# A change to a kernel

A Trainium2 kernel in raw Bass. Each change is traced through the code before it is run; then its result is given, and at the end why.

## The inputs

From the reference program:

~~~python
D_MODEL = 1024
BATCH = 1
SEQ = 1024
DEPTH = 1
N_META = 16
HG_HEADS = 8
HG_DK = 128
HG_DV = D_MODEL // HG_HEADS
HG_KWIDTH = HG_HEADS * HG_DK
HG_VWIDTH = HG_HEADS * HG_DV
CHUNK = 64
SUB = 16
POOL_WINDOWS = (2, 4, 8, 16)
POOL_GROUPS = len(POOL_WINDOWS)
POOL_WIDTH = D_MODEL
POOL_GDIM = POOL_WIDTH // POOL_GROUPS
EPS = 1e-6
IN_SIZES = (HG_KWIDTH, HG_KWIDTH, HG_VWIDTH, HG_VWIDTH, POOL_WIDTH, POOL_WIDTH, D_MODEL, D_MODEL)
IN_COLS = sum(IN_SIZES)
kernel_name = 'hybrid_hgrn2_pool_block'
_drawn_inputs = setup_inputs
def setup_inputs(seed: int = 0) -> dict:
    key = jax.random.key(seed)
    ks = jax.random.split(key, 13)
    nrm = jax.random.normal
    d = D_MODEL
    f32 = jnp.float32
    return {
        'x': nrm(ks[0], (BATCH, SEQ, d), f32),
        'meta_tokens': nrm(ks[1], (N_META, d), f32),
        'norm_w': 1.0 + 0.02 * nrm(ks[2], (DEPTH, d), f32),
        'w_in': nrm(ks[3], (DEPTH, d, IN_COLS), f32) * d ** -0.5,
        'b_in': 0.01 * nrm(ks[4], (DEPTH, IN_COLS), f32),
        'lb_logits': 0.1 * nrm(ks[5], (DEPTH + 1, HG_KWIDTH), f32),
        'hg_norm_w': 1.0 + 0.02 * nrm(ks[6], (DEPTH, HG_VWIDTH), f32),
        'pool_w': nrm(ks[7], (DEPTH, POOL_GROUPS, POOL_GDIM, POOL_GDIM), f32) * POOL_GDIM ** -0.5,
        'pool_scale': 1.0 + 0.02 * nrm(ks[8], (DEPTH, POOL_WIDTH), f32),
        'w_down_hg': nrm(ks[9], (DEPTH, HG_VWIDTH, d), f32) * HG_VWIDTH ** -0.5,
        'w_down_pool': nrm(ks[10], (DEPTH, POOL_WIDTH, d), f32) * POOL_WIDTH ** -0.5,
        'w_out': nrm(ks[11], (DEPTH, d, d), f32) * d ** -0.5,
        'final_norm_w': 1.0 + 0.02 * nrm(ks[12], (d,), f32),
    }
def setup_inputs(seed=0):
    import zlib
    import numpy as np
    out = dict(_drawn_inputs(seed))
    spreads = {}
    factors = {'meta_tokens': 4.583,
     'norm_w': 3.662,
     'b_in': 6.119,
     'hg_norm_w': 8.0,
     'pool_scale': 8.0,
     'final_norm_w': 2.89}
    for name, (base, spread) in spreads.items():
        noise = np.random.default_rng([zlib.crc32(name.encode()), seed]).standard_normal(out[name].shape)
        drawn = base * np.exp(spread * noise) if base else spread * noise
        out[name] = jnp.asarray(drawn.astype(out[name].dtype))
    for name, factor in factors.items():
        out[name] = (out[name] * factor).astype(out[name].dtype)
    return out
~~~

## The kernel

This version passes the check below. Parts that the changes do not touch are left out, as marked.

~~~python
from contextlib import ExitStack
import concourse.bass as bass
from concourse import mybir
ALU = mybir.AluOpType
ACT = mybir.ActivationFunctionType
AX = mybir.AxisListType
F32 = mybir.dt.float32
F32R = mybir.dt.float32r
U8 = mybir.dt.uint8
P = 128
D = 1024
NK = D // P
# ... lines 13 to 16 left out
CHUNKS = SEQ // P
LEVELS = 7
STEPS = 6
HALF = 512
# ... lines 21 to 25 left out
S1, S2, S3, S4 = range(4)
SUM_OF = {2: S2, 3: S1, 4: S3, 5: S4}
R_B11, R_B21, R_V6, R_V5, R_V7, R_B22, R_V4 = range(7)
SUM_MADE = {S1: 1, S3: 2, S2: 3, S4: 4}
EARLY = 2
EARLY_SUMS = [(p, s) for p in range(EARLY) for s in (S1, S2, S4)]
RING = 4
# ... lines 33 to 46 left out
PAIRS = pair_table()
N_PAIRS = len(PAIRS)
P_POOL, P_MM, P_MH, P_DH, P_DP = 18, 26, 28, 32, 36
LAST = N_PAIRS - 1
OUT = N_PAIRS
OUT_PAIRS = range(OUT, OUT + 4)
FINAL = OUT + 3
LATE = (OUT, OUT + 1)
# ... lines 55 to 58 left out
ORDER += [(p, i) for i in (0, 1, 5, 3, 2, 4, 6) for p in LATE]
ORDER += [(OUT + 2, i) for i in range(PRODUCTS)]
ORDER += [(FINAL, i) for i in (0, 1, 2, 3, 5, 4, 6)]
POS = {key: n for n, key in enumerate(ORDER)}
# ... lines 63 to 74 stand in the diff
META_AT = {p: n for n, p in enumerate(META_PAIRS)}
META_IN = {p: 1 if p >= 18 else 0 for p in META_PAIRS}
QUARTERS = ((0, 0), (1, 1), (0, 1), (1, 0))
SPILLED = [(p, x) for p in range(N_PAIRS) for x in range(4) if PAIRS[p][1 + QUARTERS[x][0]][0] in (MP, MH)]
# ... lines 79 to 81 left out
SQUARES = [(p, n, t) for n, t in ((0, 0), (0, 1), (1, 1), (1, 0)) for p in LATE]
SQUARES += [(OUT + 2, n, t) for n, t in QUARTERS]
SQUARES += [(FINAL, 0, 0), (FINAL, 0, 1), (FINAL, 1, 1), (FINAL, 1, 0)]
SQUARED = {key: n + 1 for n, key in enumerate(SQUARES)}
ROWS = [(p, n) for n in range(2) for p in LATE] + [(p, n) for p in (OUT + 2, FINAL) for n in range(2)]
# ... lines 87 to 115 left out
def hybrid_block(nc, x, meta, norm_w, wstream, pool_w, b_in, lb_logits, hg_norm_w, pool_scale, final_norm_w, out):
    names = ExitStack()
    with names:
        sem_names = [
# ... lines 120 to 133 left out
            "out_b12_loaded", "out_b12_negated", "out_v5_added", "out_v7_added", "out_loaded0", "out_loaded1", "out_loaded2", "out_loaded3", "out_loaded4", "out_loaded5",
            "out_loaded6", "out_sum_made",
            "g_loaded0", "g_loaded1", "part_made", "part_stored0", "part_stored1", "part_stored2", "part_stored3",
            "sp_loaded0", "sp_loaded1", "sp_loaded2", "m_made",
            "fnw_loaded", "xr_loaded", "z_done", "z_squared",
            "res_added00", "res_added01", "res_added10", "res_added11", "res_added20", "res_added21", "res_added30",
            "res_added31", "z_mean", "z_rstd", "z_left_mean", "z_root",
            "z_weighted", "row_left_done", "row_right_done", "left_stored0", "left_stored1", "right_stored0",
            "right_stored1",
        ]
        S = {n: names.enter_context(nc.semaphore(n)) for n in sem_names}
        tokens = x
        here = [16512]
        def at(name, shape, dtype, offset=None):
            size = 4 if dtype != U8 else 1
            for n in shape[1:]:
                size *= n
            if offset is None:
                offset = here[0]
                here[0] += (size + 31) // 32 * 32
            assert offset + size <= 229368, (name, offset + size)
            return nc.alloc_sbuf_tensor_at(name, shape, dtype, offset=offset)
# ... lines 156 to 161 left out
        o_ms = at("o_ms", [P, CHUNKS], F32)
        o_rs = at("o_rs", [P, CHUNKS], F32)
        minus_half = at("minus_half", [P, 16], F32)
        ident = at("ident", [P, P], F32)
# ... lines 166 to 176 left out
        raws = at("raws", [P, RAWS, D], F32)
# ... lines 178 to 213 left out
        xsq = at("xsq", [P, D], F32, scratch - 8192)
        xin = [at(f"xin{n}", [P, D], F32, (scratch, scratch + 4096, scratch + 8192, fg_at, scratch - 4096)[n])
               for n in range(5)]
        raw_early = at("raw_early", [P, D], F32, vt_at)
        b12_whole = at("b12_whole", [P, KH, HALF], F32, R_AT + R_V7 * 16384)
        sums_early = [at(f"sum_early{n}", [P, HALF], F32, scratch + 4160 + 2048 * n) for n in range(4)]
        nw = at("nw", [P, D], F32, scratch + 12288)
        hrow = at("hrow", [P, 2, D], F32, scratch + 16384)
# ... lines 222 to 245 left out
        side = work + 5 * 8192
        zu = [at(f"zu{n}", [P, HALF], F32, work + 1536 + 2048 * n) for n in range(4)]
        zq = [at(f"zq{n}", [P, HALF], F32, side + 2048 * n) for n in range(4)]
        gate_in = [at(f"gate_in{n}", [P, HALF], F32, side + 8192 + 2048 * n) for n in range(2)]
        sp_in = [at(f"sp_in{n}", [P, HALF], F32, side - 8192 + 2048 * n) for n in range(3)]
        pt_in = [at(f"pt_in{n}", [P, HALF], F32, side + (-2048, 8192, 10240)[n]) for n in range(3)]
        mm = at("mm", [P, NK, SEQ], F32, work)
        m = [mm[:, n, :] for n in range(NK)]
        b12_out = at("b12_out", [P, KH, HALF], F32, side)
        out_sums = [at(f"out_sum{n}", [P, HALF], F32, ring_at + RING * 4096 + 2048 * n) for n in range(4)]
# ... lines 256 to 268 stand in the diff
                (FINAL, 0, 0): right_of(6), (FINAL, 0, 1): right_of(7),
                (FINAL, 1, 1): behind(0), (FINAL, 1, 0): behind(1)}
        z = {key: at(f"z{key[0]}{key[1]}{key[2]}", [P, HALF], F32, place) for key, place in z_at.items()}
        xr_at = {(1, 0): behind(2), (1, 1): behind(3), (0, 0): behind(4), (0, 1): behind(5)}
# ... lines 273 to 275 left out
        z_rs = at("z_rs", [P, CHUNKS], F32, work + 53248 + 96)
        z_left = at("z_left", [P, CHUNKS], F32, work + 53248 + 128)
        z_root = at("z_root", [P, CHUNKS], F32, work + 53248 + 160)
        z_part = at("z_part", [P, CHUNKS], F32, work + 53248 + 192)
        acc = [names.enter_context(nc.psum_tensor(f"acc{n}", [P, HALF], F32)) for n in range(4)]
        levels = names.enter_context(nc.psum_tensor("levels", [P, 2, HALF], F32))
# ... lines 282 to 287 stand in the diff
        a_dram = nc.dram_tensor("a_spill", [NK, 2, P, HALF], F32, kind="Internal").ap()
        c_dram = nc.dram_tensor("c_spill", [NK, 2, P, HALF], F32, kind="Internal").ap()
        gate_dram = {MP: nc.dram_tensor("smp_spill", [NK, 2, P, HALF], F32, kind="Internal").ap(),
# ... lines 291 to 304 left out
        left_stored = (S["left_stored0"], S["left_stored1"])
        right_stored = (S["right_stored0"], S["right_stored1"])
# ... lines 307 to 323 left out
        def sum_made(p, s):
            if p >= OUT:
                return sums_before(p) + (S3, S1, S2, S4).index(s) + 1
# ... lines 327 to 338 left out
        def bank_of(p, i):
            if p == 1 and i in (3, 5):
                return lev
            if p in (OUT + 1, FINAL) and i in (1, 3, 5):
                return misc[0] if i == 1 else lev
            return acc[p % 2] if i in (0, 2, 4, 6) else acc[2] if i == 1 else acc[3]
        def quarter(p, n, t):
# ... lines 346 to 348 left out
            s, sm = slice(t * HALF, (t + 1) * HALF), slice(META + t * HALF, META + (t + 1) * HALF)
# ... lines 350 to 368 left out
        def turned(p, n):
            bank = misc[0] if p == 0 else acc[(p + 1) % 2]
# ... lines 371 to 373 left out
        def bias_of(p, n):
            if p >= OUT:
                return None
            mat, blk = PAIRS[p][1 + n]
            return None if isinstance(mat, str) else bias[:, blk, mat:mat + 1]
# ... lines 379 to 425 left out
        def _(sp):
            def load_raw(b):
                if b >= RAWS:
                    p, n = divmod(b - RAWS, 2)
                    sp.wait_ge(S["sums_made"], sums_before(max(p + 1, EARLY)))
                    sp.wait_ge(S["w_lo"], POS[p, 6 if n else 1] + 1)
                    if p in META_AT:
                        sp.wait_ge(S["meta_mm"], META_AT[p] + 1)
                sp.dma_start(raw[b % RAWS][:, :], wstream[b]).then_inc(raw_loaded[b % RAWS], 16)
            def load_x(i):
                if i >= 5:
                    sp.wait_ge(S["h_row"], 5 if i == 8 else i - 4)
                sp.dma_start(xin[xin_slot(i)][:, :], tokens[(i - 1) * P:i * P, :]).then_inc(x_loaded[xin_slot(i)], 16)
            sp.dma_start(xin[0][0:META, :], meta[:, :]).then_inc(x_loaded[0], 16)
# ... lines 440 to 449 left out
            sp.dma_start(raw_early[:, :], wstream[3]).then_inc(S["early_loaded"], 16)
            load_x(8)
            def begin_third(p):
                if p:
                    sp.wait_ge(S["h_row"], 8)
                sp.dma_start((sums_early if p else sums)[S3][:, :], wstream[2 * p + 1][:, 0:HALF]) \
# ... lines 456 to 458 left out
            def load_gate(u):
                n, t = QUARTERS[u % 4]
                after(sp, S["part_made"], u - 1)
                sp.wait_ge(spill_stored[u % 4], 16 * STORES_OF[P_MH + u // 4, u % 4])
                sp.dma_start(gate_in[u % 2][:, :], gate_dram[MH][2 * (u // 4) + n, t]).then_inc(g_loaded[u % 2], 16)
            def load_merge(u):
                n, t = QUARTERS[u % 4]
                if u == 0:
                    sp.wait_ge(S["r_lo"], 7 + R_V5 + 1)
                elif u == 1:
                    sp.wait_ge(S["part_made"], 16)
                sp.wait_ge(part_stored[u % 4], 16 * (u // 4 + 1))
                after(sp, S["m_made"], u - 2)
                blk = 2 * (u // 4) + n
                sp.dma_start(sp_in[u % 3][:, :], gate_dram[MP][blk, t]).then_inc(sp_loaded[u % 3], 16)
                sp.dma_start(pt_in[u % 3][:, :], part_dram[blk, t]).then_inc(sp_loaded[u % 3], 16)
            def out_operand(dst, h, n):
                b = 2 * N_PAIRS + 4 * n + 2 * h
                return sp.dma_start(dst.rearrange("p (b k) c -> p b (k c)", b=2), wstream[b:b + 2].rearrange("b p c -> p b c"))
            def load_slot(slot):
                h, n = ((0, 0), (1, 0), (1, 1), (0, 0), (1, 1), (1, 1), (1, 0))[slot]
                sp.wait_ge(S["mm_done"], POS[LAST, slot] + 1)
                out_operand(r_lo_f[slot][:, :, :], h, n).then_inc(out_loaded[slot], 16)
            for b in range(3, 2 * N_PAIRS):
# ... lines 483 to 487 left out
                if n == 1 and P_DH <= p:
                    for u in range(1 if gate_first else 0, 4):
                        if p < P_DP:
                            load_gate(4 * (p - P_DH) + u)
                        else:
                            load_merge(4 * (p - P_DP) + u)
                if n == 1 and p == P_DP + 1:
                    for x in range(4):
                        sp.wait_ge(part_stored[x], 64)
                    out_operand(b12_out[:, :, :], 0, 1).then_inc(S["out_b12_loaded"], 16)
            load_merge(12)
            load_merge(13)
# ... lines 500 to 509 stand in the diff
                    for k in range(2):
                        sp.wait_ge(left_stored[k], 32)
                        sp.wait_ge(right_stored[k], 32)
                    for r, c in ((0, 0), (0, 1), (1, 1), (1, 0)):
                        rows = out_block(FINAL, r)
                        sp.dma_start(xr[r, c][:, :], tokens[rows * P:(rows + 1) * P, c * HALF:(c + 1) * HALF]) \
# ... lines 516 to 522 stand in the diff
        @block.gpsimd
        def _(pool):
            steps = Steps(pool, S["pool_step"])
            steps.mark(pool.memset(ident[:, :], 0.0))
# ... lines 527 to 533 left out
            pool.affine_select(out=ident[:, :], in_=ident[:, :], compare_op=ALU.not_equal, fill=1.0, base=0,
# ... lines 535 to 555 left out
            def spread_masks():
# ... lines 557 to 559 left out
                for g in range(GROUPS):
                    rows = slice(g * GROUP, (g + 1) * GROUP)
# ... lines 562 to 564 left out
            def make_third(p):
                pool.wait_ge(third_begun[p], 16)
                pool.dma_start((sums_early if p else sums)[S3][:, :], wstream[2 * p][:, 0:HALF], accum_op=ALU.add) \
# ... lines 568 to 601 left out
            def o_rstd(r):
                pool.wait_ge(S["o_mean"], r + 1)
                pool.tensor_tensor(o_rs[:, :], o_ms[:, :], minus_half[:, 0:CHUNKS], ALU.pow).then_inc(S["o_rstd"], 1)
# ... lines 605 to 609 left out
            def store_spill(p, x):
                n, t = QUARTERS[x]
                mat, blk = PAIRS[p][1 + n]
# ... lines 613 to 617 left out
                pool.dma_start(gate_dram[mat][blk, t], quarter(p, n, t)).then_inc(spill_stored[x], 16)
# ... lines 619 to 655 left out
            def z_rstd(n):
                pool.wait_ge(S["z_mean"], n + 1)
                pool.tensor_tensor(z_rs[:, n:n + 1], z_ms[:, n:n + 1], minus_half[:, 0:1], ALU.pow) \
                    .then_inc(S["z_rstd"], 1)
            def add_negated(slot, added):
                pool.wait_ge(out_loaded[slot], 16)
                pool.wait_ge(S["out_b12_negated"], 1)
                pool.dma_start(r_lo_f[slot][:, :, :], b12_out[:, :, :], accum_op=ALU.add).then_inc(added, 16)
            add_negated(3, S["out_v5_added"])
            add_negated(5, S["out_v7_added"])
            residual(OUT, 0, 0)
            residual(OUT + 1, 0, 0)
            pool.wait_ge(S["out_v5_added"], 16)
            pool.wait_ge(S["out_v7_added"], 16)
            pool.dma_start(fnw[:, :], final_norm_w[0:1, :].to_broadcast([P, D])).then_inc(S["fnw_loaded"], 16)
# ... lines 671 to 678 stand in the diff
            z_rstd(2)
            z_rstd(3)
            for n, t in QUARTERS:
                residual(OUT + 2, n, t)
            z_rstd(4)
            z_rstd(5)
        @block.scalar
        def _(act):
            steps = Steps(act, S["act_step"])
            act.dma_start(nw[:, :], norm_w[0:1, :].to_broadcast([P, D])).then_inc(S["norm_row_loaded"], 16)
            act.dma_start(logits[:, :, :], lb_logits[:, :, :]).then_inc(S["logits_loaded"], 16)
            def high(o):
                p, i = ORDER[o]
                if i in SUM_OF:
                    if p < EARLY and i == 4:
                        act.wait_ge(third_made[p], 16)
                    else:
                        act.wait_ge(S["sums_made"], sum_made(p, SUM_OF[i]))
                elif p >= OUT:
                    act.wait_ge(S["m_made"], m_count(p, 0 if i == 0 else 1))
                else:
                    n = 1 if i == 6 else 0
                    act.wait_ge(raw_loaded[(2 * p + n) % RAWS], raw_count(p, n))
                after(act, S["mm_done"], o - RING + 1)
                act.activation(high_of(o), operand(o), ACT.Copy).then_inc(S["w_hi"], 1)
# ... lines 704 to 717 left out
            def first_tile(i):
                act.wait_ge(S["h_tr"], i + 1)
                lower, upper = banks_of(i, P)
                c = slice((i - 1) * P, i * P)
# ... lines 722 to 724 left out
            def second_tile(i):
                act.wait_ge(S["h_tr"], i + 1)
                lower, upper = banks_of(i, P)
                c = slice((i - 5) * P, (i - 4) * P)
# ... lines 729 to 731 left out
            def v6_high(n):
                c = slice(n * 2 * P, (n + 1) * 2 * P)
                act.wait_ge(S["v6_made"], n + 1)
                act.activation(r_hi[R_V6][:, :, c], v6_whole[:, :, c], ACT.Copy).then_inc(S["v6_hi"], 1)
            def v5_high(n):
                c = slice(n * 2 * P, (n + 1) * 2 * P)
                act.wait_ge(S["v5_made"], 2 * n + 2)
                act.activation(r_hi[R_V5][:, :, c], r_lo_f[R_V6][:, :, c], ACT.Copy).then_inc(S["v5_hi"], 1)
            def v7_high(n):
                c = slice(n * 2 * P, (n + 1) * 2 * P)
                act.wait_ge(S["v7_made"], n + 1)
                act.activation(r_hi[R_V7][:, :, c], r_lo_f[R_V7][:, :, c], ACT.Copy).then_inc(S["v7_hi"], 1)
            def v4_high(n):
                c = slice(n * 2 * P, (n + 1) * 2 * P)
# ... lines 746 to 764 left out
            def copy_late_fifth(p):
                act.wait_ge(S["mm_done"], POS[p, 5] + 1)
                leave(fifth_of(p)[:, :], bank_of(p, 5)[:, :], None).then_inc(S["copied"], 1)
# ... lines 768 to 775 left out
            def last_quarter(p):
# ... lines 777 to 823 left out
                else:
                    if p == OUT:
                        act.wait_ge(S["m_made"], 16)
# ... lines 827 to 864 left out
            def during(p, i):
                if i == 0:
                    extra(p - 1, 2)
                    last_quarter(p - 1)
                elif i == 1:
                    copy_first(p)
                    if p in META_AT and META_IN[p] == 0:
                        meta_copy(p)
                elif i == 2 and p in META_AT and META_IN[p] == 1:
                    meta_copy(p)
                elif i == 3:
                    copy_second(p)
                    extra(p, 0)
                elif i == 4:
                    copy_fifth(p)
                elif i == 5 and p in META_AT:
                    meta_place(p, 0)
                elif i == 6:
                    extra(p, 1)
                    if p in META_AT:
                        meta_place(p, 1)
                if POS[p, i] + 3 < N_PROD:
                    high(POS[p, i] + 3)
# ... lines 888 to 907 left out
            def gates(j):
                one = slice(j, j + 1)
# ... lines 910 to 1014 left out
            for j in range(1, HEADS + 1):
                p, q, r = fv(j), qg(j), j - 1
                if r:
                    prepare_even(r)
                    prepare_odd(r)
                    for i in range(4):
                        during(p, i)
                during(p, 4)
                copy_v(r)
                during(p, 5)
                during(p, 6)
                for i in range(5):
                    during(q, i)
# ... lines 1028 to 1033 left out
                during(q, 5)
                gate_sigmoid(r, q)
                during(q, 6)
# ... lines 1037 to 1050 left out
            for p in range(P_POOL, P_MH):
                for i in range(PRODUCTS):
                    during(p, i)
# ... lines 1054 to 1073 left out
            for p in range(P_MH, LAST):
                for i in range(PRODUCTS):
                    during(p, i)
# ... lines 1077 to 1087 left out
            def out_operand_high(slot):
                if slot < 3:
                    act.wait_ge(out_loaded[slot], 16)
                elif slot in (3, 5):
                    act.wait_ge(S["out_v5_added"] if slot == 3 else S["out_v7_added"], 16)
                else:
                    act.wait_ge(S["out_sum_made"], 1 if slot == 4 else 2)
                act.activation(r_hi[slot][:, :, :], r_lo_f[slot][:, :, :], ACT.Copy).then_inc(S["r_hi"], 1)
            def square_z(p, n, t):
                v, x = SQUARED[p, n, t], QUARTERS.index((n, t))
                if p == FINAL:
                    act.wait_ge(S["z_done"], v - SQUARED[FINAL, 0, 0] + 1)
# ... lines 1100 to 1108 stand in the diff
            def row_left(n):
                p, blk = ROWS[n]
# ... lines 1111 to 1121 stand in the diff
                act.wait_ge(S["z_squared"], max(SQUARED[p, blk, 0], SQUARED[p, blk, 1]))
                act.wait_ge(S["z_left_mean"], n - ROOT_FROM + 1)
# ... lines 1124 to 1179 stand in the diff
            copy_second(p)
            high(POS[p, 6])
            row_left(2)
            row_left(3)
            copy_fifth(p)
# ... lines 1185 to 1201 stand in the diff
            square_z(FINAL, 0, 0)
            copy_fifth(FINAL)
            square_z(FINAL, 0, 1)
            root_z(6)
            row_left(6)
            square_z(FINAL, 1, 1)
            square_z(FINAL, 1, 0)
            root_z(7)
            row_left(7)
        @block.tensor
        def _(pe):
# ... lines 1213 to 1268 left out
            def half(p, i, part):
                slot, bank = POS[p, i] % RING, bank_of(p, i)
                if part == 0:
# ... lines 1272 to 1281 left out
                    elif i == 3 and (p < EARLY or p in LATE):
# ... lines 1283 to 1295 left out
                    elif i == 5 and p == OUT:
                        pe.wait_ge(S["added"], ADDED[LAST, 12])
# ... lines 1298 to 1342 left out
            def v_transposes(r):
# ... lines 1344 to 1351 left out
                pe.transpose(small[0:META, VM], vt[:, 0:META], ident[:, :]).then_inc(S["v_tr"], 1)
# ... lines 1353 to 1380 left out
            def k_transposes(r):
# ... lines 1382 to 1385 left out
                pe.transpose(small[0:META, KM], kt[:, 0:META], ident[:, :]).then_inc(S["k_tr"], 1)
# ... lines 1387 to 1482 left out
        def _(dve):
# ... lines 1484 to 1509 left out
            def b21_low(i):
                c = slice((i - 1) * P, i * P)
# ... lines 1512 to 1515 left out
            def piece(i):
                return slice((i - 5) * P, (i - 4) * P)
# ... lines 1518 to 1521 left out
            def two(n):
                return slice(n * 2 * P, (n + 1) * 2 * P)
# ... lines 1524 to 1559 left out
            def low(o):
                dve.wait_ge(S["w_hi"], o + 1)
                dve.tensor_tensor(low_of(o), operand(o), high_of(o).bitcast(F32), ALU.subtract).then_inc(S["w_lo"], 1)
            def early_sum(p, s):
                a11, a12 = raw_half(p, 0, 0), raw_half(p, 0, 1)
                a21, a22 = (raw_early[:, 0:HALF], raw_early[:, HALF:D]) if p else (raw_half(0, 1, 0), raw_half(0, 1, 1))
                made, done = (sums_early if p else sums), S["sums_made"]
                if s == S1:
# ... lines 1568 to 1574 left out
                elif s == S2:
                    dve.wait_ge(done, sum_made(p, S1))
                    a, b = made[S1][:, :], a11
                else:
                    dve.wait_ge(done, sum_made(p, S2))
                    a, b = made[S2][:, :], a12
                dve.tensor_tensor(made[s][:, :], a, b, ALU.add).then_inc(done, 1)
            def weight_sums(p):
# ... lines 1583 to 1587 left out
                dve.tensor_tensor(sums[S1][:, :], a21, a22, ALU.add).then_inc(done, 1)
                dve.tensor_tensor(sums[S3][:, :], a11, a21, ALU.add).then_inc(done, 1)
                dve.wait_ge(done, sum_made(p, S1))
                dve.tensor_tensor(sums[S2][:, :], sums[S1][:, :], a11, ALU.add).then_inc(done, 1)
                dve.wait_ge(done, sum_made(p, S2))
                dve.tensor_tensor(sums[S4][:, :], sums[S2][:, :], a12, ALU.add).then_inc(done, 1)
            def quarter_free(p, x):
                kind, g = kind_of(p), (p - P_POOL) // 2
# ... lines 1596 to 1601 stand in the diff
                    dve.wait_ge(S["h_row"], CHUNKS + 1)
                elif kind == "FV" and n == 1 or p == 16 and n == 1:
                    after(dve, S["v_tr"], p // 2)
# ... lines 1605 to 1633 left out
            def add_11(p):
                quarter_free(p, 0)
                dve.wait_ge(S["mm_done"], POS[p, 1] + 1)
                dve.wait_ge(S["copied"], COPIED[p, 1])
                dve.tensor_tensor(quarter(p, 0, 0), bank_of(p, 1)[:, :], first[:, :], ALU.add).then_inc(S["added"], 1)
            def add_22(p):
                quarter_free(p, 1)
                dve.wait_ge(S["mm_done"], POS[p, 4] + 1)
                if p < EARLY or p in LATE:
                    dve.wait_ge(S["fifth_made"], p + 1 if p < EARLY else EARLY + p - OUT + 1)
                else:
                    dve.wait_ge(S["copied"], COPIED[p, 5])
                dve.scalar_tensor_tensor(quarter(p, 1, 1), bank_of(p, 4)[:, :], -1.0, fifth_of(p)[:, :], ALU.mult,
                                         ALU.add).then_inc(S["added"], 1)
            def add_12(p):
                quarter_free(p, 2)
                dve.wait_ge(S["mm_done"], POS[p, 3 if p < EARLY or p in LATE else 5] + 1)
                dve.wait_ge(S["copied"], COPIED[p, 2])
                dve.tensor_tensor(quarter(p, 0, 1), bank_of(p, 5)[:, :], second_of(p)[:, :], ALU.add).then_inc(S["added"], 1)
# ... lines 1653 to 1783 left out
            def mean_o(r):
# ... lines 1785 to 1787 left out
                dve.tensor_scalar(o_ms[:, :], o_ss[:, :], 1.0 / P, EPS, ALU.mult, ALU.add).then_inc(S["o_mean"], 1)
# ... lines 1789 to 1803 left out
            def gated_o(r):
                dve.wait_ge(S["gate_done"], 2 * r + 2)
                dve.wait_ge(S["o_tr"], r + 1)
                for q in range(2):
                    g = gt[:, q * HALF:(q + 1) * HALF]
                    dve.tensor_tensor(g, misc[q][:, :], g, ALU.mult).then_inc(S["a_made"], 1)
# ... lines 1810 to 1959 left out
            def during(p, i):
                if i == 2:
                    add_11(p)
                elif i == 5:
                    add_22(p)
                elif i == 6:
                    add_12(p)
                ahead(p, i)
                if i == 5 and p < LAST:
                    weight_sums(p + 1)
# ... lines 1970 to 2089 left out
            def merged(p, x):
# ... lines 2091 to 2096 left out
                dve.tensor_tensor(v, v, pt_in[u % 3][:, :], ALU.add).then_inc(S["m_made"], 1)
            def use(p, x):
                if PAIRS[p][0] == "DH":
                    gated_part(p, x)
                elif PAIRS[p][0] == "DP":
                    merged(p, x)
            def change(f):
# ... lines 2104 to 2128 left out
                use(p, 3)
# ... lines 2130 to 2133 left out
                add_11(q)
                add_22(q)
# ... lines 2136 to 2138 left out
                add_12(q)
                weight_sums(q + 1)
                ahead(q, 6)
                use(q, 0)
            for p in range(P_MH, P_DH - 1):
                for i in range(PRODUCTS):
                    during(p, i)
# ... lines 2146 to 2148 left out
            for i in range(PRODUCTS):
                during(P_DH + 1, i)
                if i in (0, 1, 3):
                    use(P_DH, (i + 3) // 2)
                if i in (3, 5, 6):
                    use(P_DH + 1, (0, 1, 2)[(3, 5, 6).index(i)])
            for i in range(PRODUCTS):
                during(P_DH + 2, i)
                if i == 0:
                    use(P_DH + 1, 3)
                elif i == 2:
                    use(P_DH + 2, 0)
                elif i == 4:
                    stage_sum(1, R_V5)
                elif i == 5:
                    use(P_DH + 2, 1)
                elif i == 6:
                    use(P_DH + 2, 2)
                    stage_sum(1, R_V7)
            change(1)
            for i in range(PRODUCTS):
                during(P_DP + 1, i)
                if i in (0, 1, 3):
                    use(P_DP, (i + 3) // 2)
                elif i == 4:
                    use(P_DP + 1, 0)
                elif i == 6:
                    use(P_DP + 1, 1)
            for i in range(PRODUCTS):
                during(P_DP + 2, i)
                if i < 2:
                    use(P_DP + 1, 2 + i)
                elif i == 3:
                    use(P_DP + 2, 0)
                elif i == 6:
                    use(P_DP + 2, 1)
            def out_operand_low(slot):
                dve.wait_ge(S["r_hi"], 14 + slot + 1)
                dve.tensor_tensor(r_lo[slot][:, :, :], r_lo_f[slot][:, :, :], r_hi[slot][:, :, :].bitcast(F32), ALU.subtract) \
                    .then_inc(S["r_lo"], 1)
            def out_sum(slot):
                dve.wait_ge(out_loaded[slot], 16)
                v = r_lo_f[slot][:, :, :]
                if slot == 4:
                    dve.wait_ge(S["out_v5_added"], 16)
                else:
                    dve.wait_ge(S["out_sum_made"], 1)
                dve.scalar_tensor_tensor(v, r_lo_f[3 if slot == 4 else 4][:, :, :], -1.0, v, ALU.mult, ALU.subtract) \
                    .then_inc(S["out_sum_made"], 1)
            def token_sum(p, s):
                made, done = [in_blocks(v[:, :]) for v in sums_of(p)], S["sums_made"]
                a11, a12, a21, a22 = (tokens_of_m(p, n, h) for n in range(2) for h in range(2))
                dve.wait_ge(S["m_made"], m_count(p, 0 if s == S3 else 1))
                if s == S3:
                    if p in LATE:
                        dve.wait_ge(S["w_lo"], POS[LAST, 6] + 1)
                    a, b = a11, a21
                elif s == S1:
                    a, b = a21, a22
                elif s == S2:
                    dve.wait_ge(done, sum_made(p, S1))
                    a, b = made[S1], a11
                else:
                    dve.wait_ge(done, sum_made(p, S2))
                    a, b = made[S2], a12
                dve.tensor_tensor(made[s], a, b, ALU.add).then_inc(done, 1)
            def late_fifth(p):
                dve.wait_ge(S["mm_done"], POS[p, 3] + 1)
                dve.wait_ge(S["copied"], COPIED[p, 5])
                dve.tensor_tensor(fifth_of(p)[:, :], fifth_of(p)[:, :], bank_of(p, 3)[:, :], ALU.subtract) \
                    .then_inc(S["fifth_made"], 1)
            def weigh_left(n):
# ... lines 2221 to 2229 stand in the diff
                dve.wait_ge(S["z_squared"], max(SQUARED[p, blk, 0], SQUARED[p, blk, 1]))
                steps.mark(dve.tensor_tensor(z_ms[:, one], z_ss[:, 0, t:t + 1], z_ss[:, 1, t:t + 1], ALU.add))
                steps.settle()
                dve.tensor_scalar(z_ms[:, one], z_ms[:, one], 1.0 / D, EPS, ALU.mult, ALU.add) \
                    .then_inc(S["z_mean"], 1)
            def scale_from_root(n):
                p, blk = ROWS[n]
                t, one, c = out_block(p, blk), slice(n, n + 1), 1 - blk
                dve.wait_ge(S["z_squared"], SQUARED[p, blk, 1 - c])
                dve.tensor_scalar(z_left[:, one], z_ss[:, 1 - c, t:t + 1], 1.0 / D, EPS, ALU.mult, ALU.add) \
                    .then_inc(S["z_left_mean"], 1)
                dve.wait_ge(S["z_squared"], SQUARED[p, blk, c])
                dve.wait_ge(S["z_left_mean"], n - ROOT_FROM + 1)
                steps.mark(dve.scalar_tensor_tensor(z_ms[:, one], z_ss[:, c, t:t + 1], 1.0 / D, z_left[:, one], ALU.mult,
                                                    ALU.add))
                dve.wait_ge(S["z_root"], n - ROOT_FROM + 1)
                steps.mark(dve.reciprocal(z_root[:, one], z_root[:, one]))
                steps.settle()
                steps.mark(dve.scalar_tensor_tensor(z_part[:, one], z_root[:, one], z_ms[:, one], z_root[:, one], ALU.mult,
                                                    ALU.mult))
                steps.settle()
                steps.mark(dve.tensor_scalar(z_part[:, one], z_part[:, one], -0.5, 1.5, ALU.mult, ALU.add))
                steps.settle()
# ... lines 2253 to 2261 stand in the diff
                dve.wait_ge(S["xr_loaded"], 64)
                dve.wait_ge(S["added"], ADDED[FINAL, 12 if t and not n else 22 if t else 11])
                dve.tensor_tensor(v, v, xr[n, t][:, :], ALU.add).then_inc(S["z_done"], 1)
            def final_quarter():
                v = z[FINAL, 1, 0][:, :]
                dve.wait_ge(right_stored[0], 32)
# ... lines 2268 to 2271 left out
            during(LAST, 0)
            use(LAST - 1, 2)
            during(LAST, 1)
            use(LAST - 1, 3)
# ... lines 2276 to 2373 stand in the diff
    import concourse.bacc as bacc
    from concourse.bass_utils import run_bass_kernel_spmd
    def blocks(w):
# ... lines 2377 to 2380 left out
    mats["out"] = inputs["w_out"][0].reshape(4, 2, P, 2, HALF).transpose(3, 0, 2, 1, 4).reshape(8, P, D)
    arrays = {
# ... lines 2383 to 2391 left out
        "final_norm_w": inputs["final_norm_w"].reshape(1, D),
# ... lines 2393 to 2399 left out
    args["out"] = nc.dram_tensor("out_z", (SEQ, D), F32, kind="ExternalOutput").ap()
    hybrid_block(nc, **args)
    r = run_bass_kernel_spmd(nc, [fed], core_ids=[0])
    return r.results[0]["out_z"].reshape(1, SEQ, D)
~~~

## The check

Each version is built for the chip and then run in the instruction-level simulator with its race detector on. The run must end, and the outputs must be finite and agree with the reference within bounds. A version can fail by a data race, a semaphore race, a deadlock, NaN or inf, wrong values, a read of memory that it has not written, or a refusal by the build. The simulator fills memory that was never written with NaN and refuses most reads of bytes that still belong to an earlier tile.

## Change 1, to the kernel above

~~~diff
--- before.py
+++ after.py
@@ -63,12 +63,12 @@
 N_PROD = len(ORDER)
 ADD_ORDER = [(0, 11), (0, 22), (1, 11), (0, 12), (1, 22), (1, 12)]
 ADD_ORDER += [(p, c) for p in range(2, N_PAIRS) for c in (11, 22, 12)]
-ADD_ORDER += [(p, c) for c in (11, 12, 22) for p in LATE]
+ADD_ORDER += [(p, 11) for p in LATE] + [(p, c) for p in LATE for c in (12, 22)]
 ADD_ORDER += [(OUT + 2, 11), (OUT + 2, 22), (OUT + 2, 12), (FINAL, 11), (FINAL, 12), (FINAL, 22)]
 ADDED = {key: n + 1 for n, key in enumerate(ADD_ORDER)}
 COPY_ORDER = [(p, c) for c in (1, 5, 2) for p in range(EARLY)]
 COPY_ORDER += [(p, c) for p in range(2, N_PAIRS) for c in (1, 2, 5)]
-COPY_ORDER += [(p, c) for c in (1, 5, 2) for p in LATE]
+COPY_ORDER += [(p, c) for p in LATE for c in (1, 5)] + [(p, 2) for p in LATE]
 COPY_ORDER += [(p, c) for p in (OUT + 2, FINAL) for c in (1, 2, 5)]
 COPIED = {key: n + 1 for n, key in enumerate(COPY_ORDER)}
 META_PAIRS = [p for p in range(N_PAIRS) if PAIRS[p][0] in ("FV", "U")]
@@ -256,13 +256,12 @@
         out_second = at("out_second", [P, HALF], F32, ring_at + RING * 4096 + 8192)
         out_fifth = at("out_fifth", [P, HALF], F32, ring_at + RING * 4096 + 10240)
         fnw = at("fnw", [P, D], F32, side)
-        zsq = at("zsq", [P, HALF], F32, side + 4096)
         def behind(n):
             return work + (32768 + 2048 * n if n < 4 else 49152 + 2048 * (n - 4))
         def right_of(k):
             return work + 4096 * k + 2048
-        z_at = {(OUT, 0, 0): behind(0), (OUT, 0, 1): behind(1), (OUT, 1, 0): behind(2), (OUT, 1, 1): behind(3),
-                (OUT + 1, 0, 0): behind(4), (OUT + 1, 0, 1): behind(5),
+        z_at = {(OUT, 0, 0): behind(4), (OUT, 0, 1): behind(0), (OUT, 1, 0): behind(2), (OUT, 1, 1): behind(3),
+                (OUT + 1, 0, 0): behind(5), (OUT + 1, 0, 1): behind(1),
                 (OUT + 1, 1, 0): right_of(0), (OUT + 1, 1, 1): right_of(1),
                 (OUT + 2, 0, 0): right_of(2), (OUT + 2, 0, 1): right_of(3),
                 (OUT + 2, 1, 1): right_of(4), (OUT + 2, 1, 0): right_of(5),
@@ -282,6 +281,7 @@
         lev, small = levels[:, 0, :], levels[:, 1, :]
         miscs = names.enter_context(nc.psum_tensor("miscs", [P, 2, HALF], F32))
         misc = (miscs[:, 0, :], miscs[:, 1, :])
+        zsq = misc[1]
         VM, KM, KVM = slice(128, 256), slice(256, 384), slice(384, 512)
         h_banks = ((misc[0], misc[1]), (lev, small))
         mix_banks = (lev, small, misc[0], misc[1])
@@ -500,10 +500,13 @@
             load_slot(0)
             load_merge(14)
             load_slot(1)
+            load_merge(15)
+            load_slot(3)
             load_slot(2)
-            load_merge(15)
-            for slot in range(3, 7):
-                load_slot(slot)
+            load_slot(4)
+            sp.wait_ge(S["out_v5_added"], 16)
+            load_slot(5)
+            load_slot(6)
             for n, (p, blk) in enumerate(ROWS):
                 t = out_block(p, blk)
                 if n == 4:
@@ -516,7 +519,8 @@
                             .then_inc(S["xr_loaded"], 16)
                 sp.wait_ge(S["row_right_done"], n + 1)
                 after(sp, right_stored[n % 2], 16 * (n // 2))
-                sp.dma_start(out[t * P:(t + 1) * P, HALF:D], z[p, blk, 1][:, :]).then_inc(right_stored[n % 2], 16)
+                sp.dma_start(out[t * P:(t + 1) * P, (1 - blk) * HALF:(2 - blk) * HALF], z[p, blk, 1 - blk][:, :]) \
+                    .then_inc(right_stored[n % 2], 16)
             for k in range(2):
                 sp.wait_ge(left_stored[k], 16 * (CHUNKS // 2))
                 sp.wait_ge(right_stored[k], 16 * (CHUNKS // 2))
@@ -671,8 +675,8 @@
             residual(OUT, 0, 1)
             residual(OUT + 1, 0, 1)
             residual(OUT, 1, 1)
+            z_rstd(0)
             residual(OUT + 1, 1, 1)
-            z_rstd(0)
             z_rstd(1)
             residual(OUT, 1, 0)
             residual(OUT + 1, 1, 0)
@@ -1100,9 +1104,6 @@
                 else:
                     act.wait_ge(res_added[x][p % 2], res_count(p))
                 after(act, S["z_squared"], v - 1)
-                if v == 1:
-                    act.wait_ge(S["out_v5_added"], 16)
-                    act.wait_ge(S["out_v7_added"], 16)
                 b = out_block(p, n)
                 act.activation(zsq[:, :], z[p, n, t][:, :], ACT.Square, accum_out=z_ss[:, t, b:b + 1]) \
                     .then_inc(S["z_squared"], 1)
@@ -1111,11 +1112,11 @@
                 t = out_block(p, blk)
                 act.wait_ge(S["z_weighted"], n + 1)
                 act.wait_ge(S["z_rstd"], n + 1)
-                v = z[p, blk, 0][:, :]
+                v = z[p, blk, blk][:, :]
                 act.activation(v, v, ACT.Copy, scale=z_rs[:, n:n + 1]).then_inc(S["row_left_done"], 1)
                 after(act, left_stored[n % 2], 16 * (n // 2))
                 act.wait_ge(S["row_left_done"], n + 1)
-                act.dma_start(out[t * P:(t + 1) * P, 0:HALF], v).then_inc(left_stored[n % 2], 16)
+                act.dma_start(out[t * P:(t + 1) * P, blk * HALF:(blk + 1) * HALF], v).then_inc(left_stored[n % 2], 16)
             def root_z(n):
                 p, blk = ROWS[n]
                 t = out_block(p, blk)
@@ -1124,56 +1125,55 @@
                 c = 1 - blk
                 act.activation(z_root[:, n:n + 1], z_ss[:, c, t:t + 1], ACT.Sqrt, scale=1.0 / D,
                                bias=z_left[:, n:n + 1]).then_inc(S["z_root"], 1)
-            for i in range(4):
+            for i in range(5):
                 during(LAST, i)
             out_operand_high(0)
-            during(LAST, 4)
-            out_operand_high(1)
+            during(LAST, 5)
             act.wait_ge(S["out_b12_loaded"], 16)
             act.activation(b12_out[:, :, :], b12_out[:, :, :], ACT.Copy, scale=-1.0).then_inc(S["out_b12_negated"], 1)
-            during(LAST, 5)
-            out_operand_high(2)
-            during(LAST, 6)
+            out_operand_high(1)
             last_quarter(LAST)
             p, q = LATE
+            high(POS[p, 1])
             high(POS[q, 1])
             copy_first(p)
+            out_operand_high(2)
             high(POS[p, 5])
+            out_operand_high(3)
             high(POS[q, 5])
+            copy_late_fifth(p)
+            high(POS[p, 3])
             copy_first(q)
-            high(POS[p, 3])
             high(POS[q, 3])
-            copy_late_fifth(p)
-            out_operand_high(3)
+            copy_late_fifth(q)
             high(POS[p, 2])
-            copy_late_fifth(q)
             high(POS[q, 2])
             out_operand_high(4)
             high(POS[p, 4])
+            square_z(p, 0, 0)
             high(POS[q, 4])
             out_operand_high(5)
             copy_second(p)
             high(POS[p, 6])
-            square_z(p, 0, 0)
+            out_operand_high(6)
             copy_second(q)
             high(POS[q, 6])
-            out_operand_high(6)
             square_z(q, 0, 0)
             high(POS[OUT + 2, 0])
             square_z(p, 0, 1)
-            high(POS[OUT + 2, 1])
             square_z(q, 0, 1)
             last_quarter(p)
-            high(POS[OUT + 2, 2])
             square_z(p, 1, 1)
             row_left(0)
+            high(POS[OUT + 2, 1])
             last_quarter(q)
+            high(POS[OUT + 2, 2])
+            square_z(q, 1, 1)
             high(POS[OUT + 2, 3])
-            square_z(q, 1, 1)
-            row_left(1)
             p = OUT + 2
             copy_first(p)
             high(POS[p, 4])
+            row_left(1)
             square_z(OUT, 1, 0)
             high(POS[p, 5])
             square_z(OUT + 1, 1, 0)
@@ -1185,17 +1185,17 @@
             high(POS[FINAL, 0])
             square_z(p, 0, 0)
             high(POS[FINAL, 1])
+            act.activation(o_ms[:, 0:1], ident[:, 0:1], ACT.Sqrt)
             high(POS[FINAL, 2])
-            square_z(p, 1, 1)
             last_quarter(p)
             high(POS[FINAL, 3])
-            square_z(p, 0, 1)
-            act.activation(o_ms[:, 0:1], ident[:, 0:1], ACT.Sqrt)
+            square_z(p, 1, 1)
             copy_first(FINAL)
             high(POS[FINAL, 5])
+            square_z(p, 0, 1)
             high(POS[FINAL, 4])
+            square_z(p, 1, 0)
             row_left(4)
-            square_z(p, 1, 0)
             copy_second(FINAL)
             high(POS[FINAL, 6])
             row_left(5)
@@ -1596,6 +1596,8 @@
                 n, t = QUARTERS[x]
                 if p == FINAL and x == 1:
                     dve.wait_ge(left_stored[0], 32)
+                elif p == OUT and x == 1:
+                    dve.wait_ge(S["m_made"], 16)
                 elif p == 0:
                     dve.wait_ge(S["sums_made"], len(EARLY_SUMS)) if n else dve.wait_ge(S["h_row"], 4)
                 elif p == 1 and n == 0:
@@ -2221,9 +2223,9 @@
                 p, blk = ROWS[n]
                 if n == 0:
                     dve.wait_ge(S["fnw_loaded"], 16)
-                dve.wait_ge(S["z_squared"], SQUARED[p, blk, 0])
-                v = z[p, blk, 0][:, :]
-                dve.tensor_tensor(v, v, fnw[:, 0:HALF], ALU.mult).then_inc(S["z_weighted"], 1)
+                dve.wait_ge(S["z_squared"], SQUARED[p, blk, blk])
+                v = z[p, blk, blk][:, :]
+                dve.tensor_tensor(v, v, fnw[:, blk * HALF:(blk + 1) * HALF], ALU.mult).then_inc(S["z_weighted"], 1)
             def mean_z(n):
                 p, blk = ROWS[n]
                 t, one = out_block(p, blk), slice(n, n + 1)
@@ -2253,9 +2255,9 @@
                 dve.tensor_tensor(z_rs[:, one], z_part[:, one], z_root[:, one], ALU.mult).then_inc(S["z_rstd"], 1)
             def write_right(n):
                 p, blk = ROWS[n]
-                v, one = z[p, blk, 1][:, :], slice(n, n + 1)
+                v, one = z[p, blk, 1 - blk][:, :], slice(n, n + 1)
                 dve.wait_ge(S["z_rstd"], n + 1)
-                dve.scalar_tensor_tensor(v, v, z_rs[:, one], fnw[:, HALF:D], ALU.mult, ALU.mult) \
+                dve.scalar_tensor_tensor(v, v, z_rs[:, one], fnw[:, (1 - blk) * HALF:(2 - blk) * HALF], ALU.mult, ALU.mult) \
                     .then_inc(S["row_right_done"], 1)
             def add_residual(n, t):
                 v = z[FINAL, n, t][:, :]
@@ -2276,98 +2278,102 @@
             during(LAST, 2)
             during(LAST, 3)
             use(LAST, 0)
-            out_operand_low(0)
             during(LAST, 4)
             token_sum(OUT, S3)
-            during(LAST, 5)
+            add_22(LAST)
+            low(POS[OUT + 1, 0])
+            out_operand_low(0)
             use(LAST, 1)
-            out_operand_low(1)
             add_12(LAST)
             use(LAST, 2)
             low(POS[OUT, 1])
             token_sum(OUT, S1)
-            use(LAST, 3)
             low(POS[OUT + 1, 1])
+            out_operand_low(1)
             token_sum(OUT, S2)
             token_sum(OUT, S4)
             low(POS[OUT, 5])
+            out_operand_low(2)
             for s in (S3, S1, S2, S4):
                 token_sum(OUT + 1, s)
-            out_operand_low(2)
             low(POS[OUT + 1, 5])
             add_11(OUT)
             low(POS[OUT, 3])
             out_sum(4)
-            low(POS[OUT + 1, 3])
             out_operand_low(3)
             add_11(OUT + 1)
+            low(POS[OUT + 1, 3])
             low(POS[OUT, 2])
+            out_sum(6)
+            out_operand_low(4)
             low(POS[OUT + 1, 2])
-            out_sum(6)
+            low(POS[OUT, 4])
             late_fifth(OUT)
-            out_operand_low(4)
-            low(POS[OUT, 4])
+            out_operand_low(5)
             late_fifth(OUT + 1)
+            use(LAST, 3)
+            add_12(OUT)
             low(POS[OUT + 1, 4])
-            add_12(OUT)
-            out_operand_low(5)
+            add_22(OUT)
             low(POS[OUT, 6])
             add_12(OUT + 1)
+            out_operand_low(6)
+            add_22(OUT + 1)
             low(POS[OUT + 1, 6])
-            add_22(OUT)
-            out_operand_low(6)
             low(POS[OUT + 2, 0])
-            add_22(OUT + 1)
+            for s in (S3, S1, S2):
+                token_sum(OUT + 2, s)
             weigh_left(0)
             mean_z(0)
             low(POS[OUT + 2, 1])
-            for s in (S3, S1, S2, S4):
-                token_sum(OUT + 2, s)
+            token_sum(OUT + 2, S4)
+            weigh_left(1)
+            mean_z(1)
             low(POS[OUT + 2, 2])
             write_right(0)
-            weigh_left(1)
-            mean_z(1)
             low(POS[OUT + 2, 3])
-            add_11(OUT + 2)
             write_right(1)
             low(POS[OUT + 2, 4])
+            weigh_left(2)
+            add_11(OUT + 2)
+            weigh_left(3)
+            mean_z(2)
             low(POS[OUT + 2, 5])
-            weigh_left(2)
-            mean_z(2)
+            write_right(2)
+            mean_z(3)
+            for s in (S3, S1):
+                token_sum(FINAL, s)
             low(POS[OUT + 2, 6])
-            write_right(2)
-            weigh_left(3)
-            mean_z(3)
+            write_right(3)
+            for s in (S2, S4):
+                token_sum(FINAL, s)
             low(POS[FINAL, 0])
             add_22(OUT + 2)
-            for s in (S3, S1, S2, S4):
-                token_sum(FINAL, s)
             low(POS[FINAL, 1])
-            write_right(3)
             add_12(OUT + 2)
+            weigh_left(4)
             low(POS[FINAL, 2])
             low(POS[FINAL, 3])
-            weigh_left(4)
+            weigh_left(5)
             low(POS[FINAL, 5])
+            mean_z(4)
             add_11(FINAL)
             add_residual(0, 0)
             low(POS[FINAL, 4])
-            mean_z(4)
+            write_right(4)
+            mean_z(5)
             low(POS[FINAL, 6])
-            write_right(4)
-            weigh_left(5)
-            mean_z(5)
             write_right(5)
+            weigh_left(6)
             add_12(FINAL)
             add_residual(0, 1)
-            weigh_left(6)
             scale_from_root(6)
+            add_22(FINAL)
             write_right(6)
-            add_22(FINAL)
             add_residual(1, 1)
+            weigh_left(7)
             final_quarter()
             scale_from_root(7)
-            weigh_left(7)
             write_right(7)
 def kernel(**inputs):
     import numpy as np
~~~

### Trace

1. Hunks in order.
- ADD_ORDER and COPY_ORDER for LATE are reordered (`added`, `copied` counts).
- `zsq` leaves SBUF side+4096 and becomes `misc[1]`.
- `z_at` of OUT and OUT+1 is permuted over behind(0), (1), (4), (5).
- SP: slot loads and load_merge(15) are reordered, and a wait on `out_v5_added` is added. The right store takes column half 1-blk.
- Pool: z_rstd(0) moves one place earlier.
- ACT: two waits leave square_z. row_left takes half blk. The tail is reordered, and during(LAST, 6) becomes high(POS[p, 1]).
- DVE: quarter_free(OUT, 1) gains `m_made` 16. weigh_left and write_right take halves blk and 1-blk. The tail is reordered, and during(LAST, 5) becomes add_22 plus a low.

2. Do the counts match issue order? DVE issues add_11(OUT), add_11(OUT+1), add_12(OUT), add_22(OUT), add_12(OUT+1), add_22(OUT+1), which is the new ADD_ORDER. ACT issues copy_first(p), copy_late_fifth(p), copy_first(q), copy_late_fifth(q), copy_second(p), copy_second(q), which is the new COPY_ORDER. OUT+2 keeps 11, 22, 12, and FINAL keeps 11, 12, 22.

3. Highs and lows. Taking LAST,0 as position 0, OUT,0 is 7, OUT+1,0 is 8 and OUT,1 is 9. ACT's during(LAST, 4) and (LAST, 5) issue 7 and 8, and the explicit `high(POS[p, 1])` issues 9. What else does the removed during(LAST, 6) carry? `extra(LAST, 1)`, whose body is left out; LAST is not in META_PAIRS if its kind is DP. On DVE, during(LAST, 4) reaches 7 and the explicit low(POS[OUT+1, 0]) is 8. The rest on both engines runs p1 q1 p5 q5 p3 q3 p2 q2 p4 q4 p6 q6, then OUT+2 0..6, then FINAL 0,1,2,3,5,4,6. No position is skipped or doubled.

4. use(LAST, 3) is now very late. Units u=12..15 cover (block 6, t0), (7, t1), (6, t1), (7, t0). Could the LATE operands need `m_made` 16 and deadlock? z of OUT+1 goes to right_of(0) and right_of(1), which are token-half-1 bytes of mm, so LATE consumes token half 1 and needs only 15. The old code also ran low(POS[OUT, 1]) and token_sum(OUT, S1) before use(LAST, 3). ACT's high(POS[p, 1]) then waits for use(LAST, 2), which needs load_merge(14) and nothing later on ACT.

5. Aliasing with the merge inputs. sp_in[0..2] are behind(0..2); pt_in[0] is behind(3), pt_in[1] is side+8192 = behind(4), and pt_in[2] is behind(5). u=15 uses index 0, so behind(0) and behind(3) are live until use(LAST, 3). Early writers are add_11(OUT) into behind(4), last read by u=13, and add_11(OUT+1) into behind(5), last read by u=14. Both uses precede on DVE. add_12(OUT) writes behind(0) after use(LAST, 3), whose visible last instruction reads pt_in instead. add_22(OUT) writes behind(3) after `dve.wait_ge(S["m_made"], 16)`. behind(2), written by last_quarter(OUT), has ACT's own `m_made` 16 wait. The old map would have broken here; the permutation fits the delay.

6. b12_out covers side..side+8192, and behind(4) begins at side+8192, so early z writes miss it. fnw at side is still loaded after `out_v5_added` and `out_v7_added`. The removed square_z waits protected only the old zsq at side+4096.

7. zsq in PSUM: ACT writes F32, which is legal, at 2048 bytes, one bank. bank_of in the tail gives acc, misc[0] and lev, never misc[1]; other engines therefore do not meet it there. Successive squares are ordered by `after(act, S["z_squared"], v - 1)`. Earlier head work on misc[1] lies behind the mm_done and m_made waits.

8. FINAL reuses behind(0) for (1,1). That held (OUT,0,0), stored through left_stored[0], the semaphore quarter_free waits on. Now it holds (OUT,0,1), stored through right_stored[0]. Is the reuse unordered? DVE runs add_residual(0, 0) first, with `dve.wait_ge(S["xr_loaded"], 64)`. SP issues those loads only after left_stored[k] and right_stored[k] reach 32 for both k, meaning rows 0..3 are fully stored. Thus add_22(FINAL) is safe by transitivity. Likewise behind(1) now holds (OUT+1,0,1), tracked by right_stored[1] while final_quarter waits on [0]; the same xr wait covers it. The xr buffers behind(2..5) are also loaded after all four rows.

9. Column halves: for blk=1, row_left scales z[p,1,1], weighs with fnw[512:1024], and stores columns 512:1024; the right path takes z[p,1,0] and columns 0:512. weigh_left waits SQUARED[p, blk, blk], the square of exactly that quarter. write_right follows mean_z or scale_from_root, which waits for both squares. weigh_left order is 0..7.

10. right_of writes: add_22(OUT+1) now precedes low(POS[OUT+1, 6]). It writes mm block 1, token half 1. Product 6's operand uses n=1; by the Strassen pattern it is a22, feature blocks 4..7. Readers of block 1 are product 0 and the sums S3, S1 and S2, all earlier.

11. Operand slots: out_sum(4) reads slot 3 before out_operand_low(3) overwrites it; out_sum(6) reads slot 4 before out_operand_low(4). These are same-queue read-then-write pairs, and the Trainium skill's VectorE page says the next op starts only when the pipe has emptied. The reverse direction, slot 4 written then read, has the `out_sum_made` wait.

12. Deadlock around slots. SP's new `out_v5_added` wait needs out_loaded[3] (issued before) and out_b12_negated, which ACT gives after during(LAST, 5). b12 was loaded before. ACT's out_operand_high(3) needs only those. out_operand_high(4) needs out_sum(4), which follows add_11(OUT); that needs copy_first(p), already issued. square_z(p, 0, 0) needs the pool's first residual, behind add_negated(5) and so slot 5's load. No ACT instruction after it feeds that.
DVE's out_operand_low(5) needs out_operand_high(5), after that square. add_12(OUT) needs copy_second(p), which waits on no later DVE work visible here. add_22(OUT) needs product 4, whose slot 5 and low are done.

13. Row stage. mean_z(0) needs z_squared 3: square_z(p, 0, 1) precedes row_left(0). Pool has done residual(OUT, 1, 1), fed by add_22(OUT), before z_rstd(0). residual(OUT+1, 1, 1) follows, feeding square 6, before which ACT passes row_left(0) only. mean_z(2) needs square 7, issued ahead of high(POS[OUT+2, 5]); mean_z(3) needs 8, ahead of row_left(2).
Late: mean_z(4) needs square_z(OUT+2, 0, 1), after high(POS[FINAL, 5]), while DVE has done low 5. write_right(4) needs z_rstd 5, behind residual(OUT+2, 1, 0) and ACT's last_quarter, both earlier. mean_z(5) needs the (1,0) square, issued before row_left(4). weigh_left(7) before final_quarter needs only the (1,1) square, behind row_left(6), whose z_rstd 7 comes from the earlier scale_from_root(6).

14. Sums: FINAL's sums are made before low(POS[OUT+2, 6]). Products 2..5 of OUT+1, whose sum buffers FINAL reuses, have already had their lows, which waited for their highs, and later highs waited for those products through `mm_done`; reused buffers are free. Increment order stays S3, S1, S2, S4 per pair.

15. Weighing: no fault is found. The riskiest new access is add_22(FINAL) into behind(0), guarded by the wrong-looking semaphore, but closed by `dve.wait_ge(S["xr_loaded"], 64)` behind SP's right_stored waits. Residual doubt lies in the left-out PE, residual and extra bodies. The forecast is a pass.

Verdict before the run: it passes the check (chance of passing: 82 in 100).

### Result

The version passed the check. It also gave the right result on a Trainium2 chip.

## Why change 1 passed

A near version failed with a data race:

~~~text
RaceCondition: Single-core race (core 0)
WRITE(first_94) without proper synchronization with prior op READ(first_94) which is DVE instruction #1216, but this WRITE is only synchronized with DVE instructions through #1212.
Prior Instruction I-12853 : DVE TensorTensor wait:S[copied]>=122 out=[dt.float32@z4100_183_set:[[512, 128], [1, 512]]] in=[dt.float32@miscs_set:[[1024, 128], [1, 512]], dt.float32@first_94_set:[[512, 128], [1, 512]]] op=AluOpType.add  update:S[added]++1
[cut]
~~~

From that version to this one:

~~~diff
--- before.py
+++ after.py
@@ -64,10 +64,10 @@
 ADD_ORDER = [(0, 11), (0, 22), (1, 11), (0, 12), (1, 22), (1, 12)]
 ADD_ORDER += [(p, c) for p in range(2, N_PAIRS) for c in (11, 22, 12)]
-ADD_ORDER += [(p, c) for c in (11, 12, 22) for p in LATE]
+ADD_ORDER += [(p, 11) for p in LATE] + [(p, c) for p in LATE for c in (12, 22)]
 ADD_ORDER += [(OUT + 2, 11), (OUT + 2, 22), (OUT + 2, 12), (FINAL, 11), (FINAL, 12), (FINAL, 22)]
 ADDED = {key: n + 1 for n, key in enumerate(ADD_ORDER)}
 COPY_ORDER = [(p, c) for c in (1, 5, 2) for p in range(EARLY)]
 COPY_ORDER += [(p, c) for p in range(2, N_PAIRS) for c in (1, 2, 5)]
-COPY_ORDER += [(p, c) for c in (1, 5, 2) for p in LATE]
+COPY_ORDER += [(p, c) for p in LATE for c in (1, 5)] + [(p, 2) for p in LATE]
 COPY_ORDER += [(p, c) for p in (OUT + 2, FINAL) for c in (1, 2, 5)]
 COPIED = {key: n + 1 for n, key in enumerate(COPY_ORDER)}
@@ -1597,4 +1597,6 @@
                 if p == FINAL and x == 1:
                     dve.wait_ge(left_stored[0], 32)
+                elif p == OUT and x == 1:
+                    dve.wait_ge(S["m_made"], 16)
                 elif p == 0:
                     dve.wait_ge(S["sums_made"], len(EARLY_SUMS)) if n else dve.wait_ge(S["h_row"], 4)
~~~

ACT now issues `copy_first(p)`, `copy_late_fifth(p)`, `copy_first(q)`. `add_11(OUT + 1)` reads `first` after waiting for `COPIED[OUT + 1, 1]`. The line that keeps this right is `COPY_ORDER += [(p, c) for p in LATE for c in (1, 5)] + [(p, 2) for p in LATE]`. It makes that wait include `copy_first(q)`.

The near version keeps `for c in (1, 5, 2) for p in LATE`. The name `z4100` reads as pair 41, quarter (0, 0). With 40 pairs, 120 copies come earlier. Copy 121 is (OUT, 1), and the old table gives (OUT+1, 1) number 122, exactly the message's `wait:S[copied]>=122`. In ACT's order, number 122 is `copy_late_fifth(OUT)`. `add_11(OUT + 1)` can therefore read `first` before `copy_first(OUT + 1)` writes it. The message reports a later WRITE of `first_94` unordered with that DVE read. The writer's id is cut; likely it is `copy_first(OUT + 1)`. The new table makes the wait 123.

The deciding rule comes from the code: a count on a shared semaphore names an instruction only if the table follows the issue order. `ADD_ORDER` matches DVE's new order in the same way; an unmatched `ADD_ORDER` alone was not run.

The trace in hindsight. The forecast was right. Step 2 decided it, by matching both tables to issue order.

Step 14 is false: "FINAL's sums are made before low(POS[OUT+2, 6])". Only S3 and S1 are; S2 and S4 follow that low.

Step 11 is false: "the next op starts only when the pipe has emptied". The VectorE page adds that an op which is not held starts earlier.

Steps 4 and 10 guessed at `m_count` and `tokens_of_m`. Step 6 rested on the unprinted `KH`, and step 3 on the unprinted `ahead` and `extra`. The pass and the chip run support these readings for this version, without proving each one.

To carry over. When a change reorders instructions that increment one shared semaphore, and waits take their counts from a position table, recount the table against the new issue order for each buffer that consecutive pairs share.
